# A change to a kernel

A Trainium2 kernel in raw Bass. Each change is traced through the code before it is run; then its result is given, and at the end why.

## The inputs

From the reference program:

~~~python
D_MODEL = 1024
BATCH = 1
SEQ = 1024
DEPTH = 1
CHUNK = 64
N_MEM = 256
HGRN_HEADS = 4
HGRN_DK = 128
HGRN_DV = 128
HGRN_QK = HGRN_HEADS * HGRN_DK
HGRN_WIDTH = HGRN_HEADS * HGRN_DV
SB_HEADS = 8
SB_HEAD_DIM = 64
SB_WIDTH = SB_HEADS * SB_HEAD_DIM
SB_BLOCK = 128
XATTN_HEADS = 4
XATTN_HEAD_DIM = D_MODEL // XATTN_HEADS
D_FF = ((8 * D_MODEL // 3 + 255) // 256) * 256
EPS = 1e-6
IN_SIZES = (HGRN_QK, HGRN_QK, HGRN_WIDTH, HGRN_WIDTH, SB_WIDTH, SB_WIDTH, SB_WIDTH)
IN_OFFSETS = tuple(int(v) for v in np.cumsum(IN_SIZES)[:-1])
D_IN = int(sum(IN_SIZES))
kernel_name = 'hybrid_hgrn2_stickbreaking_xattn_block'
_drawn_inputs = setup_inputs
def setup_inputs(seed: int = 0) -> dict:
    key = jax.random.key(seed)
    ks = jax.random.split(key, 20)
    def w(k, shape, fan_in):
        return jax.random.normal(k, shape, jnp.float32) * fan_in ** -0.5
    def gain(k, shape):
        return 1.0 + 0.02 * jax.random.normal(k, shape, jnp.float32)
    return dict(
        x=jax.random.normal(ks[0], (BATCH, SEQ, D_MODEL), jnp.float32),
        mem=jax.random.normal(ks[1], (BATCH, N_MEM, D_MODEL), jnp.float32),
        g_mix=gain(ks[2], (DEPTH, D_MODEL)),
        w_in=w(ks[3], (DEPTH, D_MODEL, D_IN), D_MODEL),
        lb_table=0.5 * jax.random.normal(ks[4], (DEPTH + 1, HGRN_QK), jnp.float32),
        g_hgrn=gain(ks[5], (DEPTH, HGRN_WIDTH)),
        w_gate=w(ks[6], (DEPTH, D_MODEL, 2 * D_MODEL), D_MODEL),
        w_proj_a=w(ks[7], (DEPTH, HGRN_WIDTH, D_MODEL), HGRN_WIDTH),
        w_proj_b=w(ks[8], (DEPTH, SB_WIDTH, D_MODEL), SB_WIDTH),
        w_out=w(ks[9], (DEPTH, D_MODEL, D_MODEL), D_MODEL),
        g_xattn=gain(ks[10], (DEPTH, D_MODEL)),
        g_mem=gain(ks[11], (DEPTH, D_MODEL)),
        w_xq=w(ks[12], (DEPTH, D_MODEL, D_MODEL), D_MODEL),
        w_xkv=w(ks[13], (DEPTH, D_MODEL, 2 * D_MODEL), D_MODEL),
        w_xo=w(ks[14], (DEPTH, D_MODEL, D_MODEL), D_MODEL),
        g_ffn=gain(ks[15], (DEPTH, D_MODEL)),
        w_ffn_in=w(ks[16], (DEPTH, D_MODEL, 2 * D_FF), D_MODEL),
        w_ffn_out=w(ks[17], (DEPTH, D_FF, D_MODEL), D_FF),
        g_final=gain(ks[18], (D_MODEL,)),
    )
def setup_inputs(seed=0):
    import zlib
    import numpy as np
    out = dict(_drawn_inputs(seed))
    spreads = {}
    factors = {'g_mix': 4.231,
     'lb_table': 2.915,
     'g_hgrn': 8.0,
     'g_xattn': 8.0,
     'g_mem': 8.0,
     'g_ffn': 14.431,
     'g_final': 8.453}
    for name, (base, spread) in spreads.items():
        noise = np.random.default_rng([zlib.crc32(name.encode()), seed]).standard_normal(out[name].shape)
        drawn = base * np.exp(spread * noise) if base else spread * noise
        out[name] = __import__('jax').numpy.asarray(drawn.astype(out[name].dtype))
    for name, factor in factors.items():
        out[name] = (out[name] * factor).astype(out[name].dtype)
    return out
~~~

## The kernel

This version passes the check below. Parts that the changes do not touch are left out, as marked.

~~~python
from contextlib import ExitStack
import concourse.bass as bass
from concourse import mybir
import numpy as np
ALU = mybir.AluOpType
ACT = mybir.ActivationFunctionType
F32 = mybir.dt.float32
F32R = mybir.dt.float32r
I32 = mybir.dt.int32
AX_X = mybir.AxisListType.X
P = 128
D = 1024
T = 1024
KT = D // P
HALF = 512
M = 256
HEADS = 4
CH = 128
NCH = T // CH
LEVELS = 7
DFF = 2816
FT = DFF // P
GROUPS = [(0, 8), (8, 7), (15, 7)]
# ... lines 24 to 26 left out
PROLOGUE = 4
PER_IT = 10
U_KV = PROLOGUE + HEADS * PER_IT - 4
U_TAIL = U_KV + 2 * KT
U_C = U_TAIL + 4
# ... lines 32 to 34 left out
U_G = U_F + KT
UNITS = U_G + 2 * FT + len(GROUPS) * KT
C_MASK, C_RESET, C_NEGTRI, C_NEGREST, C_SMASK, C_NEGM, C_ONES, C_IDENT = 0, 1024, 2048, 2176, 2304, 2432, 2560, 2688
C_ALL = 2816
V_MIX, V_XATTN, V_MEM, V_FFN, V_FINAL, V_HGRN, V_LB0, V_LB1, V_EPS = 0, 8, 16, 24, 32, 40, 44, 48, 52
# ... lines 40 to 56 stand in the diff
    for lev in range(LEVELS):
        m = CH >> (lev + 1)
        pair = (s // (2 * m) == t // (2 * m)) & (s % (2 * m) < m) & (t % (2 * m) >= m)
        c[:, C_MASK + lev * P:C_MASK + (lev + 1) * P] = pair
    c[:, C_MASK + LEVELS * P:C_MASK + (LEVELS + 1) * P] = s == t
    c[:, C_RESET:C_RESET + T] = (np.arange(T) % CH != 0)[None, :]
# ... lines 63 to 71 left out
w_hi_made weights_ready unit_done pair_free dve_seq
lb_diff lb_exp consts_cast x_lo x_sq x_hi x_sq_made m_lo m_sq m_hi m_sq_made norm0_pe m_stored m_loaded h_ready
hgrn_sig hgrn_f hgrn_lf
iT_done vtok_copied at_zero d_ready e_ready qk_ready s_done pred_done
# ... lines 76 to 85 left out
""".split()
def build(nc, xT, memT, vecs, cst, weights, out):
    ctx = ExitStack()
    with ctx:
        sem = {n: ctx.enter_context(nc.semaphore(n)) for n in SEMS}
        base = (nc.sbuf_base + 31) // 32 * 32
        K = 1024
# ... lines 93 to 100 left out
        raw = at("raw", RING, [P, 2, D])
        w_hi = at("w_hi", RING + 8 * K, [P, 2, D], F32R)
        w_lo = at("w_lo", RING + 16 * K, [P, 2, D], F32R)
        R = at("R", R0, [P, T])
# ... lines 105 to 110 left out
        mask = at("mask", W0, [P, LEVELS + 1, P])
        reset = at("reset", W0 + 4 * K, [P, T])
        outr = at("outr", W0 + 8 * K, [P, 2, T])
# ... lines 114 to 120 left out
        fq, iv, qh, og = (at(n, P0 + 4 * i * K, [P, T]) for i, n in enumerate(("fq", "iv", "qh", "og")))
        Dl = [fq, iv]
        kk, bb = at("kk", U0, [P, T]), at("bb", U0 + 4 * K, [P, T])
        vtok, AT = at("vtok", U0 + 8 * K, [P, NCH, P]), at("AT", U0 + 12 * K, [P, NCH, P])
# ... lines 125 to 127 left out
        QK = [at(f"QK{i}", U0 + (36 + 4 * i) * K, [P, T]) for i in range(2)]
# ... lines 129 to 141 left out
        kvo = at("kvo", W0 + 4 * K, [P, 4, M])
# ... lines 143 to 148 left out
        Rm = at("Rm", S0 + 1536 + 256, [P, M])
# ... lines 150 to 161 left out
        px = at("px", X0 + 20 * K, [P, 4, M])
        pxT = at("pxT", X0 + 24 * K, [P, 2, HALF])
        gt, ut = at("gt", T0, [P, T]), at("ut", T0 + 4 * K, [P, T])
        ps = ctx.enter_context(nc.psum_tensor("ps", [P, 8, HALF], F32))
        def wide(b):
            return ps[:, b:b + 2, :].rearrange("p a b -> p (a b)")
        gate_d = nc.dram_tensor("gate_d", [16, P, T], F32).ap()
        kv_d = nc.dram_tensor("kv_d", [16, P, M], F32).ap()
        y_d = nc.dram_tensor("y_d", [2, 8, P, T], F32).ap()
        m_d = nc.dram_tensor("m_d", [2, P, KT, M], F32).ap()
# ... lines 172 to 175 left out
        raw_in = [sem["raw0_in"], sem["raw1_in"]]
# ... lines 177 to 179 left out
        kv_stored = [sem[f"kv{i}_stored"] for i in range(4)]
# ... lines 181 to 183 left out
        def _(sp):
            sp.dma_start(vec[:], vecs).then_inc(sem["vec_in"], 16)
            sp.dma_start(raw[:, 0], weights[0]).then_inc(raw_in[0], 16)
            for i in range(4):
                sp.dma_start(x0[:, 2 * i:2 * i + 2], xT[:, 2 * i:2 * i + 2]).then_inc(x_in[i], 16)
                if i == 0:
                    sp.dma_start(raw[:, 1], weights[1]).then_inc(raw_in[1], 16)
            sp.dma_start(mem0[:], memT).then_inc(sem["mem_in"], 16)
            with sp.Fori(1, UNITS // 2) as p:
                for s in range(2):
                    sp.wait_ge(sem["weights_ready"], p * 2 + (s - 1))
# ... lines 195 to 214 stand in the diff
                for k in range(k0, k1):
                    if ready:
                        pe.wait_ge(sem[ready[0]], ready[1] + k)
                    wh, wl = (w[:, s, (kb + k) * P:(kb + k + 1) * P] for w in (w_hi, w_lo))
                    for n, (w, a) in enumerate(((wh, hi), (wh, lo), (wl, hi))):
                        for c, (bank, cols) in enumerate(dest):
                            mm = pe.matmul(bank, w, a[:, k, cols], start=(k == 0 and n == 0),
                                           stop=(k == kts - 1 and n == 2), skip_group_check=True)
                if k1 == kts and last:
                    mm.then_inc(sem["unit_done"], 1)
            def halves(b):
                return [(ps[:, b, :], slice(0, HALF)), (ps[:, b + 1, :], slice(HALF, T))]
            def begin(u, since=2):
                pe.wait_ge(sem["weights_ready"], u + 1)
                pe.wait_ge(sem["pair_free"], u + (3 - since))
            def unit(u, s, hi, lo, b, since=2, kts=KT, ready=None):
                begin(u, since)
                k_steps(u, s, hi, lo, halves(b), 0, kts, kts=kts, ready=ready)
            def norm_sum(acc, cols, b):
                n = min(cols, HALF)
                for c in range(cols // n):
                    mm = pe.matmul(ps[:, b + c, 0:n], ones[:], acc[:, c * n:(c + 1) * n], start=True, stop=True)
                return mm
            for w in range(PROLOGUE):
# ... lines 239 to 243 left out
                if w == PROLOGUE - 1:
                    pe.wait_ge(sem["m_sq"], KT)
                    norm_sum(SQm, M, 6).then_inc(sem["norm0_pe"], 1)
            pe.wait_ge(sem["consts_cast"], 1)
            pe.wait_ge(sem["norm_sqrt"], 2)
            def head_round(it, last):
                U = it * PER_IT + PROLOGUE
                pe.wait_ge(sem["pair_free"], U + 1)
                pe.wait_ge(sem["yb_f32"], it * 4 + 4)
                for c in range(NCH):
                    mm = pe.transpose(ps[:, 4 + c // 4, (c % 4) * P:(c % 4 + 1) * P], iv[:, c * P:(c + 1) * P], ident[:])
                mm.then_inc(sem["iT_done"], 1)
                def fill(first, k0, k1, since=2):
                    for n in range(k0, k1):
                        w, k = first + n // KT, n % KT
                        if k == 0:
                            begin(U + w, since)
                        k_steps(U + w, w % 2, A_hi, A_lo, halves(2 * (w % 2)), k, k + 1)
                pe.wait_ge(sem["z_copied"], it * SB_N + 1)
                fill(0, 0, KT)
                for lev in range(LEVELS + 1):
                    b = 4 + 2 * ((lev + 1) % 2)
                    if lev < LEVELS:
                        pe.wait_ge(sem["qk_ready"], it * LEVELS + lev + 1)
                        ks = qs = QK[lev % 2]
                    else:
                        ks, qs = kk, qh
                    if lev == 1:
                        pe.wait_ge(sem["vtok_copied"], it + 1)
# ... lines 273 to 280 stand in the diff
                pe.wait_ge(sem["pred_done"], it * (LEVELS + 1) + LEVELS)
                for c in range(NCH):
                    mm = pe.transpose(ps[:, 6 + c // 4, (c % 4) * P:(c % 4 + 1) * P], Ke[:, c * P:(c + 1) * P], ident[:])
                mm.then_inc(sem["keT_done"], 1)
                fill(3, 0, 2)
                pe.wait_ge(sem["keT_copied"], it + 1)
                pe.wait_ge(sem["pred_done"], it * (LEVELS + 1) + LEVELS + 1)
                for c in range(NCH - 1):
                    mm = pe.matmul(ps[:, 4 + c // 4, (c % 4) * P:(c % 4 + 1) * P], Ketok[:, c, :], vtok[:, c, :],
                                   start=True, stop=True)
                mm.then_inc(sem["u_done"], 1)
                fill(3, 2, 4)
                for c in range(NCH):
                    o = ps[:, 6 + c // 4, (c % 4) * P:(c % 4 + 1) * P]
                    mm = pe.matmul(o, vtok[:, c, :], AT[:, c, :], start=True, stop=(c == 0))
                    if c:
                        pe.wait_ge(sem["state_ready"], it * (NCH - 1) + c)
                        mm = pe.matmul(o, St[:, c, :], Qe[:, c * P:(c + 1) * P], start=False, stop=True)
                mm.then_inc(sem["o_done"], 1)
                fill(3, 4, 8)
                pe.wait_ge(sem["osq_ready"], it + 1)
                norm_sum(QK[1], T, 4).then_inc(sem["hms_done"], 1)
# ... lines 303 to 310 stand in the diff
                    c, j = SB_STEPS[s]
                    g = it * SB_N + s
                    if s:
                        pe.wait_ge(sem["z_copied"], g + 1)
                    for a in range(2):
                        for n, q in enumerate((Q2h, Q2l)):
                            mm = pe.matmul(ps[:, 2 + a, sb_columns(s):HALF], K2[:, a, j * P:(j + 1) * P],
                                           q[:, a, c * HALF + sb_columns(s):(c + 1) * HALF], start=(n == 0), stop=(n == 1))
                    mm.then_inc(sem["z_done"], 1)
                def cumulate(s, sel, name, first):
                    for a in range(2):
                        for n, x in enumerate((sph[s % 2], spl[s % 3])):
                            mm = pe.matmul(ps[:, 4 + a, sb_columns(s):HALF], sel[:], x[:, a, sb_columns(s):HALF],
                                           start=(first and n == 0), stop=True, skip_group_check=True)
                    mm.then_inc(sem[name], 1)
                def values(s):
# ... lines 327 to 330 left out
                    for a in range(2):
                        for n, x in enumerate((ah, al)):
                            mm = pe.matmul(ps[:, 6 + a, sb_columns(s):HALF], V2[:, j, a, :], x[:, a, sb_columns(s):HALF],
# ... lines 334 to 346 stand in the diff
                def cumulate_block(s):
                    pe.wait_ge(sem["spl_done"], it * SB_N + s + 1)
                    if s == 4:
# ... lines 350 to 368 left out
            with pe.Fori(0, HEADS - 1) as it:
                head_round(it, False)
            head_round(HEADS - 1, True)
            pe.wait_ge(sem["pair_free"], U_TAIL + 2)
            pe.wait_ge(sem["z_copied"], HEADS * SB_N + 1)
            for i in range(4):
                unit(U_TAIL + i, i % 2, A_hi, A_lo, 2 * (i % 2))
            pe.wait_ge(sem["yb_f32"], HEADS * 4 + 4)
            pe.wait_ge(sem["pair_free"], U_C + 2)
            pe.wait_ge(sem["y_loaded"], 32)
            with pe.Fori(0, KT // 2) as p:
# ... lines 380 to 396 left out
            def attend(h, more):
                def fill(k0, k1):
                    for n in range(k0, k1) if more else ():
                        w, k = n // KT, n % KT
                        if k == 0:
                            begin(h * 2 + (U_E + 2 + w))
                        k_steps(h * 2 + (U_E + 2 + w), w, B_hi, B_lo, halves(2 * w), k, k + 1)
                def scores(hf):
                    if hf == 0:
                        pe.wait_ge(sem["pair_free"], h * 2 + (U_E + 4))
                    pe.wait_ge(sem["p_exp"], h * 2 + (hf + 1))
                    for tt in range(4):
                        for ds in range(2):
                            t = hf * HALF + tt * P
                            mm = pe.matmul(ps[:, 4 + tt // 2, (tt % 2) * M:(tt % 2 + 1) * M], qx[:, ds, t:t + P],
                                           kx[:, bass.ds(h * 2 + ds, 1), :].rearrange("p o m -> p (o m)"),
                                           start=(ds == 0), stop=(ds == 1))
                    mm.then_inc(sem["s_ready"], 1)
                def turn(hf):
                    pe.wait_ge(sem["p_done"], h * 2 + (hf + 1))
                    pe.wait_ge(sem["oE_lo"], h * 2 + (hf + 1))
                    for tt in range(4):
                        for mt in range(2):
                            mm = pe.transpose(ps[:, 6 + mt, tt * P:(tt + 1) * P], px[:, tt, mt * P:(mt + 1) * P], ident[:])
                    mm.then_inc(sem["pT_pe"], 1)
                def values(hf):
                    pe.wait_ge(sem["pT_done"], h * 2 + (hf + 1))
                    for ds in range(2):
                        for mt in range(2):
                            mm = pe.matmul(ps[:, 6 + ds, :], vxt[:, mt, ds * P:(ds + 1) * P], pxT[:, mt, :],
                                           start=(mt == 0), stop=(mt == 1))
                    mm.then_inc(sem["oE_pe"], 1)
# ... lines 429 to 431 left out
                for ds in range(2):
                    for mt in range(2):
                        mm = pe.transpose(ps[:, 6, mt * M + ds * P:mt * M + (ds + 1) * P],
                                          vx[:, ds, mt * P:(mt + 1) * P], ident[:])
                mm.then_inc(sem["vtokE_pe"], 1)
# ... lines 437 to 454 left out
            u0 = U_G
# ... lines 456 to 465 left out
        def _(dve):
# ... lines 467 to 500 left out
            def leave(u, dst, b, r=R):
                dve.wait_ge(sem["unit_done"], u + 1)
                dve.tensor_tensor(dst, b, r[:], ALU.mult).then_inc(sem["pair_free"], 1)
# ... lines 504 to 513 left out
            def head_round(it, last):
                seq["base"], seq["n"] = it * LINKS + seq0, 0
                U = it * PER_IT + PROLOGUE
                dve.wait_ge(sem["hgrn_sig"], it * 3 + 1)
                link(dve.tensor_scalar(fq[:], fq[:], lb[:, 1, bass.ds(it, 1)], lb[:, 0, bass.ds(it, 1)], ALU.mult, ALU.add))
                dve.tensor_scalar(bb[:], fq[:], TINY, None, ALU.max).then_inc(sem["hgrn_f"], 1)
                dve.tensor_scalar(kk[:], fq[:], -1.0, 1.0, ALU.mult, ALU.add)
                dve.wait_ge(sem["hgrn_sig"], it * 3 + 3)
                dve.tensor_tensor(qh[:], qh[:], El[1][:], ALU.mult)
                dve.tensor_tensor(og[:], og[:], QK[0][:], ALU.mult)
                dve.memset(AT[:], 0.0).then_inc(sem["at_zero"], 1)
                dve.wait_ge(sem["hgrn_lf"], it + 1)
                link(dve.tensor_tensor_scan(bb[:], reset[:], QK[1][:], 0.0, ALU.mult, ALU.add))
                def diff(lev):
                    m = CH >> (lev + 1)
# ... lines 529 to 533 left out
                    dve.tensor_tensor(d3, b3, b3[:, :, m - 1:m].broadcast_to([P, n, 2 * m]), ALU.subtract)\
                       .then_inc(sem["d_ready"], 1)
                def weigh(lev):
                    m = CH >> (lev + 1)
                    dve.wait_ge(sem["e_ready"], it * 9 + lev + 1)
                    if lev >= 2:
                        dve.wait_ge(sem["s_done"], it * (LEVELS + 1) + lev - 1)
                    e, k, q, o = (x[:].rearrange("p (n h m) -> p n h m", h=2, m=m) for x in (El[lev % 2], kk, qh, QK[lev % 2]))
                    dve.tensor_tensor(o[:, :, 0], e[:, :, 0], k[:, :, 0], ALU.mult)
                    dve.tensor_tensor(o[:, :, 1], e[:, :, 1], q[:, :, 1], ALU.mult).then_inc(sem["qk_ready"], 1)
                def pick(lev):
                    b = 4 + 2 * ((lev + 1) % 2)
                    dve.wait_ge(sem["s_done"], it * (LEVELS + 1) + lev + 1)
                    if lev:
                        dve.wait_ge(sem["pred_done"], it * (LEVELS + 1) + lev)
# ... lines 549 to 556 stand in the diff
                for lev in range(1, LEVELS):
                    if lev + 1 < LEVELS:
                        diff(lev + 1)
                    weigh(lev)
                    pick(lev - 1)
                    if lev == 2:
                        dve.wait_ge(sem["yb_stored"], it * 32 + 32)
                        dve.wait_ge(sem["unit_done"], U + 1)
# ... lines 565 to 574 stand in the diff
                dve.wait_ge(sem["e_ready"], it * 9 + 8)
                dve.tensor_tensor(Qe[:], qh[:], El[1][:], ALU.mult).then_inc(sem["qe_ready"], 1)
                dve.wait_ge(sem["e_ready"], it * 9 + 9)
                dve.tensor_tensor(Ke[:], kk[:], El[0][:], ALU.mult).then_inc(sem["ke_ready"], 1)
                pick(LEVELS - 1)
                pick(LEVELS)
                leave(U + 2, vf[:], wide(0))
                dve.wait_ge(sem["u_done"], it + 1)
                for c in range(1, NCH):
                    u = ps[:, 4 + (c - 1) // 4, ((c - 1) % 4) * P:((c - 1) % 4 + 1) * P]
                    if c == 1:
                        dve.tensor_copy(St[:, 1, :], u).then_inc(sem["state_ready"], 1)
                    else:
                        dve.wait_ge(sem["state_ready"], it * (NCH - 1) + c - 1)
                        dve.scalar_tensor_tensor(St[:, c, :], St[:, c - 1, :], El[1][:, c * P - 1:c * P], u,
                                                 ALU.mult, ALU.add).then_inc(sem["state_ready"], 1)
                out_unit(3)
                dve.wait_ge(sem["kq_hi"], it * 6 + 6)
                lo_of = lambda dst, src, hi: dve.tensor_tensor(dst, src, hi.bitcast(F32), ALU.subtract)
# ... lines 594 to 601 left out
                vps = ps[:, 6:8, :].rearrange("p a (c h d) -> p (a c) h d", h=2, d=64)
                dve.tensor_tensor(V2[:, :, :, 64:128], vps, V2[:, :, :, 0:64].bitcast(F32), ALU.subtract).then_inc(sem["v_lo"], 1)
                dve.wait_ge(sem["hr_ready"], it + 1)
                link(dve.scalar_tensor_tensor(of[:], of[:], vec[:, bass.ds(it + V_HGRN, 1)], rf[:], ALU.mult, ALU.mult))
                dve.tensor_tensor(of[:], of[:], og[:], ALU.mult).then_inc(sem["y_f32"], 1)
# ... lines 607 to 613 stand in the diff
                    if s >= 3:
                        dve.wait_ge(sem["cum1_done"], it * SB_N + s - 2)
                        dve.wait_ge(sem["cum2_done"], it * (SB_N - 2) + sum(j > 0 for _, j in SB_STEPS[:s - 2]))
# ... lines 617 to 619 left out
                def softplus(s):
# ... lines 621 to 623 left out
                    if SB_DIAGONAL[s]:
                        op.then_inc(sem["sp_pre"], 1)
                        dve.wait_ge(sem["sp_pre"], it * n_diag + sum(SB_DIAGONAL[:s]) + 1)
                        e = el[s % 3][:, :, sb_columns(s):sb_columns(s) + P]
                        op = dve.tensor_tensor(e, e, smask[:].unsqueeze(1).broadcast_to([P, 2, P]), ALU.mult)
# ... lines 629 to 633 left out
                def log_a(s):
                    dve.wait_ge(sem["cum1_done"], it * SB_N + s + 1)
                    z = zs[s % 3][:, :, sb_columns(s):]
                    op = dve.tensor_tensor(z, z, ps[:, 4:6, sb_columns(s):HALF], ALU.add)
                    if SB_DIAGONAL[s]:
                        op.then_inc(sem["la_pre"], 1)
                        dve.wait_ge(sem["la_pre"], it * n_diag + sum(SB_DIAGONAL[:s]) + 1)
                        z = zs[s % 3][:, :, sb_columns(s):sb_columns(s) + P]
                        op = dve.tensor_tensor(z, z, negm[:].unsqueeze(1).broadcast_to([P, 2, P]), ALU.add)
# ... lines 643 to 651 left out
                def leave_o(s):
                    dve.wait_ge(sem["av_done"], it * SB_N + s + 1)
                    dve.tensor_copy(ybf[0:64], ps[64:128, 6, :])
                    link(dve.tensor_copy(ybf[64:128], ps[64:128, 7, :]))
                    dve.tensor_tensor(ybf[0:64], ps[0:64, 6, :], ybf[0:64], ALU.add).then_inc(sem["yb_f32"], 1)
                    dve.tensor_tensor(ybf[64:128], ps[0:64, 7, :], ybf[64:128], ALU.add).then_inc(sem["yb_f32"], 1)
                def y_lo(c):
# ... lines 659 to 679 stand in the diff
                        softplus(s + 1)
                    if s + 2 < SB_N:
# ... lines 682 to 696 stand in the diff
                head_round(it, False)
            head_round(HEADS - 1, True)
            assert seq["n"] == LINKS, seq["n"]
# ... lines 700 to 702 left out
            for i in range(4):
                leave(U_TAIL + i, tail[:, i], wide(2 * (i % 2)))
            with dve.Fori(0, KT // 2) as p:
                for s in range(2):
                    n, u = p * 2 + s, p * 2 + (U_C + s)
                    dve.wait_ge(sem["unit_done"], u + 1)
                    dve.wait_ge(sem["gates_sig"], n * 2 + 2)
                    dve.tensor_tensor(t1[s][:], wide(4 * s), ga[s][:], ALU.mult).then_inc(sem["t1_done"], 1)
                    dve.tensor_tensor(t2[:], wide(4 * s + 2), gb[s][:], ALU.mult).then_inc(sem["pair_free"], 1)
                    dve.wait_ge(sem["t1_done"], n + 1)
                    dve.wait_ge(sem["pair_free"], u + 3)
# ... lines 714 to 719 left out
            def residual(u0, k, g, olds, where):
# ... lines 721 to 723 left out
                with dve.Fori(0, KT // 2) as p:
                    for s in range(2):
                        n = p * 2 + s
                        i = n + k * KT
                        dve.wait_ge(sem["unit_done"], n + (u0 + 1))
# ... lines 729 to 731 left out
                        dve.tensor_tensor(where(n, s), wide(2 * s), old[s][:], ALU.add).then_inc(sem["pair_free"], 1)
# ... lines 733 to 747 left out
            def queries(h, s):
                dve.wait_ge(sem["unit_done"], h * 2 + (U_E + 1 + s))
                dve.scalar_tensor_tensor(qx[:, s], wide(2 * s), 1.0 / 16, R[:], ALU.mult, ALU.mult)\
                   .then_inc(sem["pair_free"], 1)
# ... lines 752 to 762 left out
            def turned(i):
                dve.wait_ge(sem["pT_pe"], i + 1)
                dve.tensor_copy(pxT[:], ps[:, 6:8, :]).then_inc(sem["pT_done"], 1)
            def out_lo(h, hf):
                dve.wait_ge(sem["oE_hi"], h * 2 + (hf + 1))
                dst = (slice(None), bass.ds(h * 2, 2), slice(hf * HALF, (hf + 1) * HALF))
                dve.tensor_tensor(A_lo[dst], ps[:, 6:8, :], A_hi[dst].bitcast(F32), ALU.subtract).then_inc(sem["oE_lo"], 1)
# ... lines 770 to 786 left out
            u0 = U_G
            for gi, (f0, nf) in enumerate(GROUPS):
                with dve.Fori(0, nf) as f:
                    i = f + f0
                    dve.wait_ge(sem["unit_done"], f * 2 + (u0 + 1))
                    scaled(gt[:], wide(0), R[:]).then_inc(sem["pair_free"], 1)
                    dve.wait_ge(sem["unit_done"], f * 2 + (u0 + 2))
                    dve.wait_ge(sem["f_lo"], i + 1)
                    scaled(ut[:], wide(2), R[:]).then_inc(sem["pair_free"], 1)
                    dve.wait_ge(sem["f_silu"], i + 1)
                    dve.wait_ge(sem["pair_free"], f * 2 + (u0 + 4))
# ... lines 798 to 800 left out
                u1 = u0 + 2 * nf
                last = gi == len(GROUPS) - 1
# ... lines 803 to 805 left out
                with dve.Fori(0, KT // 2) as p:
                    for s in range(2):
                        n = p * 2 + s
                        dve.wait_ge(sem["unit_done"], n + (u1 + 1))
                        dve.tensor_tensor(one(X, n), one(X, n), wide(2 * s), ALU.add).then_inc(sem["pair_free"], 1)
# ... lines 811 to 814 left out
                u0 = u1 + KT
# ... lines 816 to 820 left out
        def _(act):
            def f(dst, src, func=ACT.Copy, **kw):
                return act.activation(dst, src, func, **kw)
# ... lines 824 to 835 left out
            for c0, w, dst in ((C_MASK, (LEVELS + 1) * P, mask[:].rearrange("p a b -> p (a b)")), (C_RESET, T, reset[:]),
# ... lines 837 to 843 left out
            def split_norm(src, g, hi, tmp, n, arrived):
                for k in range(KT):
                    act.wait_ge(*arrived(k))
                    f(hi[:, k], src[:, k], ACT.Copy, scale=vec[:, g + k:g + k + 1]).then_inc(sem[f"{n}_hi"], 1)
# ... lines 848 to 852 left out
            f(sq0[:], wide(4), ACT.Sqrt, scale=1.0 / D, bias=eps()).then_inc(sem["norm_sqrt"], 1)
# ... lines 854 to 857 left out
            act.wait_ge(sem["norm0_pe"], 2)
            f(sqm[:], ps[:, 6, 0:M], ACT.Sqrt, scale=1.0 / D, bias=eps()).then_inc(sem["norm_sqrt"], 1)
            act.wait_ge(sem["m_lo"], KT)
# ... lines 861 to 866 stand in the diff
                    act.wait_ge(sem["pair_free"], U + (i + 3))
                left(-1)
                f(fq[:], fq[:], ACT.Sigmoid).then_inc(sem["hgrn_sig"], 1)
                f(El[1][:], qh[:], ACT.Sigmoid).then_inc(sem["hgrn_sig"], 1)
                f(QK[0][:], og[:], ACT.Sigmoid).then_inc(sem["hgrn_sig"], 1)
# ... lines 872 to 875 left out
                f(vtok[:].rearrange("p c v -> p (c v)"), wide(4)).then_inc(sem["vtok_copied"], 1)
                for lev in range(LEVELS):
                    m = CH >> (lev + 1)
                    act.wait_ge(sem["d_ready"], it * (LEVELS + 1) + lev + 1)
                    if lev >= 2:
                        act.wait_ge(sem["qk_ready"], it * LEVELS + lev - 1)
# ... lines 882 to 884 left out
                act.wait_ge(sem["qk_ready"], it * LEVELS + LEVELS - 1)
                f(El[1][:], bb[:], ACT.Exp).then_inc(sem["e_ready"], 1)
                act.wait_ge(sem["d_ready"], it * (LEVELS + 1) + LEVELS + 1)
                act.wait_ge(sem["qk_ready"], it * LEVELS + LEVELS)
                f(El[0][:], Dl[0][:], ACT.Exp).then_inc(sem["e_ready"], 1)
                act.wait_ge(sem["keT_done"], it + 1)
                f(Ketok[:].rearrange("p c v -> p (c v)"), wide(6)).then_inc(sem["keT_copied"], 1)
                act.wait_ge(sem["o_done"], it + 1)
                f(of[:], wide(6))
                f(QK[1][:], wide(6), ACT.Square).then_inc(sem["osq_ready"], 1)
                def store(w):
                    left(w)
                    s = w % 2
                    act.dma_start(row(gate_d, it * 3 + (w - 3)), outr[:, s]).then_inc(out_stored[s], 16)
# ... lines 899 to 903 left out
                vps = ps[:, 6:8, :].rearrange("p a (c h d) -> p (a c) h d", h=2, d=64)
                f(V2[:, :, :, 0:64], vps).then_inc(sem["v_hi"], 1)
                act.wait_ge(sem["hms_done"], it + 1)
                f(rf[:], wide(4), ACT.Ln, scale=1.0 / P, bias=eps()).then_inc(sem["hln"], 1)
                act.wait_ge(sem["hln"], it + 1)
                f(rf[:], rf[:], ACT.Exp, scale=-0.5).then_inc(sem["hr_ready"], 1)
                store(3)
                act.wait_ge(sem["y_f32"], it + 1)
                f(ya_hi[:], of[:]).then_inc(sem["y_hi_done"], 1)
                if last:
                    act.wait_ge(sem["s_done"], (it + 1) * (LEVELS + 1))
                    for i, m in enumerate((M_hi, M_lo)):
                        act.dma_start(m[:].bitcast(F32), m_d[i]).then_inc(sem["m_loaded"], 16)
                store(4)
# ... lines 918 to 924 stand in the diff
                    act.wait_ge(sem["z_done"], it * SB_N + s + 1)
                    f(zs[s % 3][:, :, sb_columns(s):], ps[:, 2:4, sb_columns(s):HALF]).then_inc(sem["z_copied"], 1)
                def exp_nu(s):
# ... lines 928 to 934 left out
                def softplus_hi(s):
                    act.wait_ge(sem["sp_done"], it * SB_N + s + 1)
                    if s >= 2:
                        act.wait_ge(sem["cum1_done"], it * SB_N + s - 1)
                        act.wait_ge(sem["cum2_done"], it * (SB_N - 2) + sum(j > 0 for _, j in SB_STEPS[:s - 1]))
# ... lines 940 to 948 left out
                    if s:
                        act.wait_ge(sem["av_done"], it * SB_N + s)
                    f(ah[:, :, sb_columns(s):], zs[s % 3][:, :, sb_columns(s):]).then_inc(sem["ah_done"], 1)
# ... lines 952 to 961 stand in the diff
                ln_one(0)
# ... lines 963 to 972 stand in the diff
                        exp_nu(s + 2)
# ... lines 974 to 986 stand in the diff
                act.dma_start(row(y_d[1], it + HEADS), yb_lo[:].bitcast(F32)).then_inc(sem["yb_stored"], 16)
            with act.Fori(0, HEADS - 1) as it:
                head_round(it, False)
# ... lines 990 to 994 left out
            for t in kv_stored:
# ... lines 996 to 1004 left out
            for i in range(4):
                act.wait_ge(sem["pair_free"], U_TAIL + i + 3)
# ... lines 1007 to 1023 left out
            def residual(u0, k, g, src, where, store_new):
                act.wait_ge(sem["unit_done"], u0)
                for s in range(2):
                    act.dma_start(old[s][:], src(s)).then_inc(old_in[s], 16)
                def tiles(p, more):
                    for s in range(2):
                        n = p * 2 + s
                        act.wait_ge(sem["pair_free"], n + (u0 + 3))
# ... lines 1032 to 1043 left out
            def rms(k):
                act.wait_ge(sem["norm_pe"], k)
                f(sq[:], wide(4), ACT.Sqrt, scale=1.0 / D, bias=eps()).then_inc(sem["norm_sqrt"], 1)
# ... lines 1047 to 1050 left out
            act.dma_start(kx[:], kv_d[0:KT].rearrange("k p m -> p k m")).then_inc(sem["kx_in"], 16)
            def load_v(h):
                act.dma_start(vx[:], kv_d[bass.ds(h * 2 + KT, 2)].rearrange("k p m -> p k m")).then_inc(sem["vx_in"], 16)
            load_v(0)
            def attend(h, more):
# ... lines 1056 to 1058 left out
                f(vxt[:].rearrange("p a m -> p (a m)"), ps[:, 6, :]).then_inc(sem["vtokE_done"], 1)
                for hf in range(2):
# ... lines 1061 to 1070 left out
                    f(A_hi[:, bass.ds(h * 2, 2), hf * HALF:(hf + 1) * HALF], ps[:, 6:8, :]).then_inc(sem["oE_hi"], 1)
# ... lines 1072 to 1076 left out
            u0 = U_G
            for gi, (f0, nf) in enumerate(GROUPS):
                with act.Fori(0, nf) as ff:
                    act.wait_ge(sem["pair_free"], ff * 2 + (u0 + 3))
# ... lines 1081 to 1084 left out
                u1 = u0 + 2 * nf
                if gi == len(GROUPS) - 1:
                    with act.Fori(0, KT) as n:
                        act.wait_ge(sem["pair_free"], n + (u1 + 3))
# ... lines 1089 to 1091 left out
                u0 = u1 + KT
# ... lines 1093 to 1102 left out
def _stream(w_in, w_gate, w_proj_a, w_proj_b, w_out, w_xq, w_xkv, w_xo, w_ffn_in, w_ffn_out):
    units = []
# ... lines 1105 to 1142 left out
~~~

## The check

Each version is built for the chip and then run in the instruction-level simulator with its race detector on. The run must end, and the outputs must be finite and agree with the reference within bounds. A version can fail by a data race, a semaphore race, a deadlock, NaN or inf, wrong values, a read of memory that it has not written, or a refusal by the build. The simulator fills memory that was never written with NaN and refuses most reads of bytes that still belong to an earlier tile.

## Change 1, to the kernel above

~~~diff
--- before.py
+++ after.py
@@ -40,17 +40,20 @@
 V_ALL = 56
 SB_STEPS = [(0, j) for j in range(3, -1, -1)] + [(1, j) for j in range(7, -1, -1)]
 SB_N = len(SB_STEPS)
-SB_LATE = 3
 SB_DIAGONAL = [j * P >= c * HALF for c, j in SB_STEPS]
 def sb_columns(s):
     c, j = SB_STEPS[s]
     return max(0, j * P - c * HALF)
-def sb_fill(i, last):
-    if last:
-        return max(0, i - SB_LATE) * 2 * KT * KT // (2 * SB_N + 1 - SB_LATE)
-    return i * 4 * KT // (2 * SB_N + 1)
-def kv_done(i):
-    return sb_fill(i, True) // KT
+def sb_places(last):
+    units = [(5, 4)] + [(6 + w, 1 if last else 4) for w in range(2 * KT if last else 4)]
+    steps = [(w, k, weight) for w, weight in units for k in range(KT)]
+    places, total, seen = [[] for _ in range(2 * SB_N + 1)], sum(x for _, _, x in steps), 0
+    for w, k, weight in steps:
+        places[seen * len(places) // total].append((w, k))
+        seen += weight
+    return places
+def sb_complete(last, i):
+    return [w for w, k in sb_places(last)[i] if k == KT - 1]
 def constants():
     c = np.zeros((P, C_ALL), np.float32)
     s, t = np.arange(P)[:, None], np.arange(P)[None, :]
@@ -195,20 +198,22 @@
                     sp.dma_start(raw[:, s], row(weights, p * 2 + s)).then_inc(raw_in[s], 16)
         @block.gpsimd
         def _(pool):
-            def split(u, s, n, first):
-                pool.wait_ge(raw_in[s], n * 16 + 16)
-                if not first:
-                    pool.wait_ge(sem["unit_done"], u - 1)
-                pool.nop(nofuse=True)
-                pool.tensor_copy(w_hi[:, s], raw[:, s]).then_inc(sem["w_hi_made"], 1)
+            def split(u, s, n, first=False, hi=True):
+                if hi:
+                    pool.wait_ge(raw_in[s], n * 16 + 16)
+                    if not first:
+                        pool.wait_ge(sem["unit_done"], u - 1)
+                    pool.nop(nofuse=True)
+                    pool.tensor_copy(w_hi[:, s], raw[:, s]).then_inc(sem["w_hi_made"], 1)
                 pool.wait_ge(sem["w_hi_made"], u + 1)
                 pool.tensor_tensor(w_lo[:, s], raw[:, s], w_hi[:, s].bitcast(F32),
                                    ALU.subtract).then_inc(sem["weights_ready"], 1)
             for s in range(2):
-                split(s, s, 0, True)
-            with pool.Fori(1, UNITS // 2) as p:
-                for s in range(2):
-                    split(p * 2 + s, s, p, False)
+                split(s, s, 0, first=True)
+            for u0, u1, hi in ((2, U_KV, True), (U_KV, U_TAIL, False), (U_TAIL, UNITS, True)):
+                with pool.Fori(u0 // 2, u1 // 2) as p:
+                    for s in range(2):
+                        split(p * 2 + s, s, p, hi=hi)
         @block.tensor
         def _(pe):
             def k_steps(u, s, hi, lo, dest, k0, k1, kts=KT, kb=0, last=True, ready=None):
@@ -273,8 +278,13 @@
                     elif lev >= 2:
                         pe.wait_ge(sem["pred_done"], it * (LEVELS + 1) + lev - 1)
                     for c in range(NCH):
-                        mm = pe.matmul(ps[:, b + c // 4, (c % 4) * P:(c % 4 + 1) * P],
-                                       ks[:, c * P:(c + 1) * P], qs[:, c * P:(c + 1) * P], start=True, stop=True)
+                        if lev < LEVELS:
+                            s = ps[:, b, c * CH // 2:(c + 1) * CH // 2]
+                            q = qs[:, c * P:(c + 1) * P].rearrange("p (n h m) -> p n h m", h=2, m=CH >> (lev + 1))[:, :, 1]
+                        else:
+                            s = ps[:, b + c // 4, (c % 4) * P:(c % 4 + 1) * P]
+                            q = qs[:, c * P:(c + 1) * P]
+                        mm = pe.matmul(s, ks[:, c * P:(c + 1) * P], q, start=True, stop=True)
                     mm.then_inc(sem["s_done"], 1)
                     fill(1, 2 * lev, 2 * lev + 2)
                 pe.wait_ge(sem["ke_ready"], it + 1)
@@ -303,8 +313,8 @@
                 for c in range(NCH):
                     mm = pe.transpose(ps[:, 6 + c // 4, (c % 4) * P:(c % 4 + 1) * P], vf[:, c * P:(c + 1) * P], ident[:])
                 mm.then_inc(sem["vT_done"], 1)
-                fill(4, 0, 16)
-                pe.wait_ge(sem["pair_free"], U + 8)
+                fill(4, 0, 8)
+                pe.wait_ge(sem["pair_free"], U + 7)
                 pe.wait_ge(sem["kq_lo"], it + 1)
                 pe.wait_ge(sem["hr_ready"], it + 1)
                 def scores(s):
@@ -334,13 +344,13 @@
                                            start=(s in (0, 4) and n == 0), stop=True, skip_group_check=True)
                     mm.then_inc(sem["av_done"], 1)
                 def fill_next(i):
-                    for n in range(sb_fill(i, last), sb_fill(i + 1, last)):
-                        w, k = 6 + n // KT, n % KT
-                        if n == 0 and last:
+                    for w, k in sb_places(last)[i]:
+                        of_memory = last and w > 5
+                        if k == 0:
+                            begin(U + w, since=2 if of_memory and w > 6 else 1)
+                        if k == 0 and w == 6 and last:
                             pe.wait_ge(sem["m_loaded"], 32)
-                        if k == 0:
-                            begin(U + w, since=2 if last else 1)
-                        if last:
+                        if of_memory:
                             k_steps(U + w, w % 2, M_hi, M_lo, [(ps[:, w % 2, 0:M], slice(0, M))], k, k + 1)
                         else:
                             k_steps(U + w, w % 2, A_hi, A_lo, halves(0), k, k + 1)
@@ -549,8 +559,17 @@
                     else:
                         dve.wait_ge(sem["at_zero"], it + 1)
                     dve.nop(nofuse=True)
-                    dve.copy_predicated(AT[:], mask[:, lev, :].bitcast(I32).unsqueeze(1).broadcast_to([P, NCH, P]),
-                                        ps[:, b:b + 2, :].rearrange("p a (c t) -> p (a c) t", t=P)).then_inc(sem["pred_done"], 1)
+                    if lev < LEVELS:
+                        m = CH >> (lev + 1)
+                        n = CH // (2 * m)
+                        at_q = AT[:].rearrange("p c (n h m) -> p c n h m", h=2, m=m)[:, :, :, 1]
+                        of_q = mask[:, lev, :].rearrange("p (n h m) -> p n h m", h=2, m=m)[:, :, 1]
+                        op = dve.copy_predicated(at_q, of_q.bitcast(I32).unsqueeze(1).broadcast_to([P, NCH, n, m]),
+                                                 ps[:, b, :].rearrange("p (c n m) -> p c n m", n=n, m=m))
+                    else:
+                        op = dve.copy_predicated(AT[:], mask[:, lev, :].bitcast(I32).unsqueeze(1).broadcast_to([P, NCH, P]),
+                                                 ps[:, b:b + 2, :].rearrange("p a (c t) -> p (a c) t", t=P))
+                    op.then_inc(sem["pred_done"], 1)
                 diff(0)
                 diff(1)
                 weigh(0)
@@ -565,10 +584,10 @@
                         dve.scalar_tensor_tensor(qf[:], wide(0), 0.125, R[:], ALU.mult, ALU.mult).then_inc(sem["pair_free"], 1)
                     if lev == 6:
                         leave(U + 1, kf[:], wide(2))
-                def out_unit(w):
+                def out_unit(w, b=None):
                     s = w % 2
                     dve.wait_ge(out_stored[s], it * (16 * (2 if s else 1)) + 16 * ((w - 3) // 2 + 1))
-                    leave(U + w, outr[:, s], wide(2 * s))
+                    leave(U + w, outr[:, s], wide(2 * s if b is None else b))
                 b3 = bb[:].rearrange("p (n w) -> p n w", w=CH)
                 dve.tensor_tensor(Dl[0][:].rearrange("p (n w) -> p n w", w=CH), b3[:, :, CH - 1:CH].broadcast_to([P, NCH, CH]),
                                   b3, ALU.subtract).then_inc(sem["d_ready"], 1)
@@ -607,7 +626,6 @@
                 out_unit(4)
                 dve.wait_ge(sem["y_hi_done"], it + 1)
                 dve.tensor_tensor(ya_lo[:], of[:], ya_hi[:].bitcast(F32), ALU.subtract).then_inc(sem["y_lo_done"], 1)
-                out_unit(5)
                 n_diag = sum(SB_DIAGONAL)
                 def neg_abs(s):
                     dve.wait_ge(sem["z_copied"], it * SB_N + s + 2)
@@ -659,21 +677,23 @@
                     dve.wait_ge(sem["yb_hi"], it * 2 + c + 1)
                     cc = slice(c * HALF, (c + 1) * HALF)
                     dve.tensor_tensor(yb_lo[:, cc], ybf[:], yb_hi[:, cc].bitcast(F32), ALU.subtract).then_inc(sem["yb_lo"], 1)
-                def leave_kv(i):
-                    for w in range(kv_done(i), kv_done(i + 1)):
-                        if w >= 4:
-                            dve.wait_ge(kv_stored[w % 4], 16 * (w // 4))
-                        leave(U + 6 + w, kvo[:, w % 4], ps[:, w % 2, 0:M], Rm)
+                def leave_place(i):
+                    for w in sb_complete(last, i):
+                        if w == 5:
+                            out_unit(5, 0)
+                        elif last:
+                            if w >= 10:
+                                dve.wait_ge(kv_stored[(w - 6) % 4], 16 * ((w - 6) // 4))
+                            leave(U + w, kvo[:, (w - 6) % 4], ps[:, w % 2, 0:M], Rm)
+                        else:
+                            leave(U + w, (fq, qh, iv, og)[w - 6][:], wide(0))
                 neg_abs(0)
                 neg_abs(1)
                 softplus(0)
                 softplus_lo(0)
                 for s in range(SB_N):
                     log_a(s)
-                    if last:
-                        leave_kv(2 * s)
-                    elif s in (3, 6, 9):
-                        leave(U + 5 + s // 3, (fq, qh, iv)[s // 3 - 1][:], wide(0))
+                    leave_place(2 * s)
                     if s == 4:
                         leave_o(3)
                     if s + 1 < SB_N:
@@ -682,15 +702,11 @@
                         neg_abs(s + 2)
                     if s + 1 < SB_N:
                         softplus_lo(s + 1)
-                    if last:
-                        leave_kv(2 * s + 1)
+                    leave_place(2 * s + 1)
                     a_lo(s)
                     if s == 5:
                         y_lo(0)
-                if last:
-                    leave_kv(2 * SB_N)
-                else:
-                    leave(U + 9, og[:], wide(0))
+                leave_place(2 * SB_N)
                 leave_o(SB_N - 1)
                 y_lo(1)
             with dve.Fori(0, HEADS - 1) as it:
@@ -861,6 +877,10 @@
             act.dma_start(m_d[0], M0_hi[:].bitcast(F32)).then_inc(sem["m_stored"], 16)
             act.dma_start(m_d[1], M0_lo[:].bitcast(F32)).then_inc(sem["m_stored"], 16)
             act.wait_ge(sem["m_stored"], 32)
+            def weights_hi(u):
+                act.wait_ge(raw_in[u % 2], (u // 2 + 1) * 16)
+                act.wait_ge(sem["unit_done"], u - 1)
+                f(w_hi[:, u % 2], raw[:, u % 2]).then_inc(sem["w_hi_made"], 1)
             def head_round(it, last):
                 U = it * PER_IT + PROLOGUE
                 def left(i):
@@ -918,7 +938,6 @@
                 act.wait_ge(sem["y_lo_done"], it + 1)
                 act.dma_start(row(y_d[0], it), ya_hi[:].bitcast(F32)).then_inc(sem["y_stored"], 16)
                 act.dma_start(row(y_d[1], it), ya_lo[:].bitcast(F32)).then_inc(sem["y_stored"], 16)
-                store(5)
                 def copy_z(s):
                     if s >= 3:
                         act.wait_ge(sem["al_done"], it * SB_N + s - 2)
@@ -952,10 +971,17 @@
                 def y_hi(c):
                     act.wait_ge(sem["yb_f32"], it * 4 + 2 * c + 6)
                     f(yb_hi[:, c * HALF:(c + 1) * HALF], ybf[:]).then_inc(sem["yb_hi"], 1)
-                def store_kv(i0, i1):
-                    for w in range(kv_done(i0), kv_done(i1)):
-                        left(6 + w)
-                        act.dma_start(kv_d[w], kvo[:, w % 4]).then_inc(kv_stored[w % 4], 16)
+                def store_place(i):
+                    for w in sb_complete(last, i):
+                        if w == 5:
+                            store(5)
+                        elif last:
+                            left(w)
+                            act.dma_start(kv_d[w - 6], kvo[:, (w - 6) % 4]).then_inc(kv_stored[(w - 6) % 4], 16)
+                def split_place(i):
+                    for w in sb_complete(last, i):
+                        if last and w + 2 < 6 + 2 * KT:
+                            weights_hi(U + w + 2)
                 copy_z(0)
                 exp_nu(0)
                 copy_z(1)
@@ -963,10 +989,13 @@
                 exp_nu(1)
                 softplus_hi(0)
                 ln_one(1)
+                if last:
+                    weights_hi(U_KV)
                 for s in range(SB_N):
                     if s + 2 < SB_N:
                         copy_z(s + 2)
                     exp_a(s)
+                    split_place(2 * s)
                     if s + 1 < SB_N:
                         softplus_hi(s + 1)
                     if s + 2 < SB_N:
@@ -974,13 +1003,12 @@
                     a_hi(s)
                     if s + 2 < SB_N:
                         ln_one(s + 2)
-                    if last:
-                        store_kv(max(0, 2 * s), 2 * s + 1)
-                        store_kv(2 * s + 1, 2 * s + 2)
+                    store_place(2 * s)
+                    store_place(2 * s + 1)
+                    split_place(2 * s + 1)
                     if s == 4:
                         y_hi(0)
-                if last:
-                    store_kv(2 * SB_N, 2 * SB_N + 1)
+                store_place(2 * SB_N)
                 y_hi(1)
                 act.wait_ge(sem["yb_lo"], it * 2 + 2)
                 act.dma_start(row(y_d[0], it + HEADS), yb_hi[:].bitcast(F32)).then_inc(sem["yb_stored"], 16)
~~~

### Trace

1. Hunks in diff order.
- `sb_places`/`sb_complete` replace `sb_fill`/`kv_done`. There are 25 places, and unit 5 joins units 6 onward.
- Pool `split` gains `hi`. Units 40 to 55 get only `w_lo` from Pool.
- PE level scores: levels 0 to 6 stream only the query halves into one bank, `b`.
- PE: `fill(4, 0, 8)`, `pair_free` wait U+7, and `fill_next` by places in banks 0 and 1.
- DVE `pick`: predicated copy on query halves.
- DVE `out_unit` takes a bank; `out_unit(5)` moves; `leave_place` replaces `leave_kv`.
- ACT `weights_hi`, `store_place`, `split_place`; `store(5)` moves.

2. Constants. U_KV = 4+40-4 = 40, U_TAIL = 56, and the last head has U = 34. Unit w=5 is 39, and w=6 to 21 are 40 to 55. The Pool ranges 2..40, 40..56 and 56..UNITS have even borders, so every unit is covered once.

3. Places, last head. The total weight is 8·4+128 = 160. Unit 5 has `seen` 0..28, giving places 0,0,1,1,2,3,3,4. Unit 6 starts at 32 (place 5) and ends at 39 (place 6). Later ends are 7, 8, 9, 11, 12, 13, 14, 16, 17, 18, 19, 21, 22, 23, 24. On other heads the total is also 160, and units 5 to 9 end at 4, 9, 14, 19, 24. The largest index is 159·25//160 = 24, within the 25 lists.

4. PSUM pairs. Can unit 5 enter banks 0,1 while unit 4 is there? `begin(U + w, since=1)` waits for `pair_free` U+7, which is unit 4 left. Scores use banks 2,3, last held by unit 3, and `pe.wait_ge(sem["pair_free"], U + 7)` covers that as well. `out_unit(5, 0)` becomes `wide(0)`, the right banks. Unit 6 (since=1) waits for unit 5. Unit 7 in bank 1 (since=2) waits for pair_free U+8, again unit 5 left. Unit 8 in bank 0 waits for unit 6. All are ordered.

5. Halved scores. Eight chunks of 64 fp32 fill exactly one 2 KiB bank, the limit the Trainium skill gives for a matmul output. At level 0, m=64 and n=1; at level 3, m=8 and n=8; at level 6, m=1 and n=64. Each gives 64 moving columns. The mask is true only where `t % (2 * m) >= m`, so the discarded columns were never copied. `at_q`, `of_q` and the PSUM view are all [P, 8, n, m] in the same order. That is three free dims, and the existing `vps` operand of a tensor_tensor also has three. Only one tensor input is PSUM. The output is [P, 64] against a moving view [P, n, m]; the counts are equal. Level 7 still writes both banks from b=4, after the wait for pick(5). AT's unwritten query positions stay at the memset zero.

6. Moved unit 5. `out_unit(5)` keeps its `out_stored` wait. Its destination `outr[:, 1]` is not one that `kvo` (W0+4K to W0+8K) overlaps. `store(5)` follows `left(5)` through `store_place(4)`, before the next head's out_unit(3). The order of stores on slot 1 remains 3, 5.

7. Other heads. Units 6 to 9 go to fq, qh, iv, og as before. The bank is free for the next head because `yb_f32` is raised by `leave_o(SB_N - 1)`, after `leave_place(24)`.

8. Last-head kv slots. For w=10 the wait is `kv_stored[0]` 16, and for w=21 it is `kv_stored[3]` 48. Stores run in ACT order after `left(w)`. The store of w=6 is issued at place 6 and slot 0 is rewritten at place 11, so the ring closes.

9. ACT's weight split. `weights_hi(40)` waits for `raw_in[0]` 336 and `unit_done` 39, so unit 38, the earlier user of slot 0, is done. The call after unit 5 gives 41 and waits for `unit_done` 40. Completions w=5 to 19 give units 41 to 55, sixteen in all with 40. Pool's low half waits for `w_hi_made` u+1, so the unit_done guard reaches w_lo too. SP refills raw only after `weights_ready`, which follows both reads. At unit 56 Pool has already waited for 56 high splits, so its increment is ordered.

10. Handover at 39/40. Can ACT's increment for 40 meet Pool's wait of 40 for unit 39? Raw load 40 needs only `weights_ready` 39, and unit_done 39 says nothing of unit 39's high split. What could order them is PE's `begin` of unit 39 in place 0: if that comes before scores(1), ACT's `copy_z(1)` orders Pool's split first. The position of `fill_next(0)` is in left-out lines. In time, Pool's split of 39 needs only unit 37 done and its raw data, and unit 37 ends before the stick-breaking part. ACT arrives after two z copies and `softplus_hi(0)`. This is the weakest order in the change.

11. Deadlock through ACT. `split_place(2s)` follows `exp_a(s)` and waits for a unit finished in place 2s. DVE's `leave_place(2s)` stands before `softplus(s+1)`, on the same unit. Unit 8 starts in place 7 and needs `split_place(6)`, in ACT step s=3, after copy_z(5). Unit 9 starts in place 8 and needs place 7, the end of s=3. Unit 21 starts in place 23 and needs place 22, in s=11. The chain closes if scores(s+2) is issued before place 2s+1; that order is left out and is not guessed at.

12. Weighing. Banks, slots, counts, masks and shapes show no fault on the printed lines. The riskiest new access is the second engine on `w_hi_made` at 39/40. The unit-40 calls wait for `raw_in` and `unit_done`, and ordering against unit 39 hangs on `begin`'s `weights_ready` 40 through `copy_z(1)`. The printed lines do not show this order broken. The forecast is a pass, with a semaphore race as the main alternative and a hang behind it.

Verdict before the run: it passes the check (chance of passing: 56 in 100).

### Result

The version failed with a semaphore race.

~~~text
SemaphoreRace: Activation (I-6357) increments semaphore 109:w_hi_made from 40 to 41 and is not ordered after Pool (I-224)'s wait for it >= 40, which can be met by Pool (I-220) (incremented it to 40) and also by this update: on hardware the wait may pass after either.
~~~

## Trying a fix

Step 10 found this. Activation's I-6357 is `weights_hi(U_KV)`, raising `w_hi_made` from 40 to 41; Pool's I-224 is unit 39's wait for 40, counting I-220. A `weights_ready` wait for `u` orders each Activation increment after Pool's wait for the previous unit.

~~~diff
--- before.py
+++ after.py
@@ -879,4 +879,5 @@
             act.wait_ge(sem["m_stored"], 32)
             def weights_hi(u):
+                act.wait_ge(sem["weights_ready"], u)
                 act.wait_ge(raw_in[u % 2], (u // 2 + 1) * 16)
                 act.wait_ge(sem["unit_done"], u - 1)
~~~

Pool reaches `weights_ready` 40 only with unit 39's low half, after its wait on `w_hi_made`, so increment 41 is ordered after that wait. Later calls use the same chain. The added wait closes no cycle: unit u-1 has its high half before `weights_hi(u)` runs. The remaining risk is a second fault in the last head, either a hang through the left-out order of scores and fills or wrong reuse of a slot. Chance of passing: 80 in 100.

The patched version passed the check.

The run confirms that the added wait removes the race; the patched version was not run on a chip. It cures the fault with more order than needed: each Activation split also waits for the previous unit's low half, giving up that overlap. One such wait before `weights_hi(U_KV)` should do, since Activation makes the later increments in its own order; that form was not run. The forecast's "unit u-1 has its high half before `weights_hi(u)` runs" does not hold at the call for 40: unit 39's copy is Pool's, and only the added wait orders it first. No cycle follows there, because Pool's split of 39 needs nothing from that call.

## Why change 1 failed

An increment that a wait did not count, but that can also meet it in place of one it counted, must be ordered after that wait or after the increments it counted; the simulator's message states the missing order. Before the change Pool alone raised `w_hi_made`, so its own sequence of copy and wait supplied that order.

Whether a chip would be harmed is unclear, and not run. An early release would let the subtraction follow the copy unguarded. Both cover the same 128 partitions from start 0, so each Q7 core reads what it wrote itself. The Trainium skill's measured stale reads (page "GPSIMD Engine Reference") concern partitions written by a different core; they do not settle whether a core can outrun its own write.

The trace in hindsight. Step 10 found the exact pair, 39 and 40, then let it go for a timing argument: unit 37 ends early and ACT arrives after two z copies and `softplus_hi(0)`. Being early is not an order. Step 12 then turned the burden round with "The printed lines do not show this order broken"; a pass needs a line that establishes the order.

The printed code supplied the test. In the failing version `weights_hi` contains two waits, and neither concerns `w_hi_made` or `weights_ready`. The suggested link, `begin` of unit 39 reaching ACT through `copy_z(1)`, rested on left-out lines, and the message shows that no such order holds.

Step 9 checked the return to Pool at unit 56, which holds because Pool has waited for 56 by then. The same demand at the entry, unit 40, would have failed. The hang weighed in step 11 was not met: the patched version keeps that placement and passes.

To carry over. When a change gives a counting semaphore a second incrementing engine, check at each handover, for every wait that does not count the new engine's increment, that the increment is ordered after that wait or after the increments it counted, directly or through a chain of waits; a wait on another semaphore without such a chain, or an expected time lead, does not order the increments.
